# A change to a kernel

A Trainium2 kernel in raw Bass. Each change is traced through the code before it is run; then its result is given, and at the end why.

## The inputs

From the reference program:

~~~python
D_MODEL = 1024
BATCH = 1
SEQ = 1024
DEPTH = 2
HEAD_DIM = 128
HEADS_PER_GROUP = 4
ATT_PATTERNS = ((128, 1), (512, 4), (2048, 16))
N_GROUPS = 3
N_ATT_HEADS = N_GROUPS * HEADS_PER_GROUP
ATT_QKV_WIDTH = N_ATT_HEADS * HEAD_DIM
ATT_OUT_WIDTH = HEADS_PER_GROUP * HEAD_DIM
ATT_BLOCK = 64
NEG_INF = -1e30
LRU_WIDTH = D_MODEL
LRU_BLOCKS = 4
LRU_BLOCK_WIDTH = LRU_WIDTH // LRU_BLOCKS
CONV_WIDTH = 4
CONV_LEFT = 2
RG_C = 8.0
NORM_EPS = 1e-6
IN_WIDTH = 3 * ATT_QKV_WIDTH + ATT_OUT_WIDTH + 2 * LRU_WIDTH + 2 * D_MODEL
kernel_name = "hybrid_dilated_attn_rglru_encoder"
_drawn_inputs = setup_inputs
def setup_inputs(seed: int = 0) -> dict:
    key = jax.random.key(seed)
    ks = jax.random.split(key, 16)
    f32 = jnp.float32
    nrm = lambda k, shp, scale: jax.random.normal(k, shp, f32) * scale
    a_init = jax.random.uniform(ks[11], (DEPTH, 2, LRU_WIDTH), f32, 0.9, 0.999)
    p0 = a_init ** (1.0 / RG_C)
    return {
        "x": nrm(ks[0], (BATCH, SEQ, D_MODEL), 1.0),
        "norm_g": 1.0 + nrm(ks[1], (DEPTH, D_MODEL), 0.1),
        "w_in": nrm(ks[2], (DEPTH, D_MODEL, IN_WIDTH), D_MODEL ** -0.5),
        "b_gate": nrm(ks[3], (DEPTH, 2 * D_MODEL), 0.1),
        "conv_w": nrm(ks[4], (DEPTH, CONV_WIDTH, LRU_WIDTH), CONV_WIDTH ** -0.5),
        "conv_b": nrm(ks[5], (DEPTH, LRU_WIDTH), 0.05),
        "rg_w_a": nrm(ks[6], (DEPTH, 2, LRU_BLOCKS, LRU_BLOCK_WIDTH, LRU_BLOCK_WIDTH), LRU_BLOCK_WIDTH ** -0.5),
        "rg_b_a": nrm(ks[7], (DEPTH, 2, LRU_WIDTH), 0.1),
        "rg_w_x": nrm(ks[8], (DEPTH, 2, LRU_BLOCKS, LRU_BLOCK_WIDTH, LRU_BLOCK_WIDTH), LRU_BLOCK_WIDTH ** -0.5),
        "rg_b_x": nrm(ks[9], (DEPTH, 2, LRU_WIDTH), 0.1),
        "rg_lam": jnp.log(p0) - jnp.log1p(-p0),
        "w_o_att": nrm(ks[12], (DEPTH, ATT_OUT_WIDTH, D_MODEL), ATT_OUT_WIDTH ** -0.5),
        "w_o_lru": nrm(ks[13], (DEPTH, LRU_WIDTH, D_MODEL), LRU_WIDTH ** -0.5),
        "w_out": nrm(ks[14], (DEPTH, D_MODEL, D_MODEL), D_MODEL ** -0.5),
        "final_g": 1.0 + nrm(ks[15], (D_MODEL,), 0.1),
    }
def setup_inputs(seed=0):
    import zlib
    import numpy as np
    out = dict(_drawn_inputs(seed))
    spreads = {}
    factors = {'rg_b_a': 5.793, 'rg_b_x': 3.164}
    for name, (base, spread) in spreads.items():
        noise = np.random.default_rng([zlib.crc32(name.encode()), seed]).standard_normal(out[name].shape)
        drawn = base * np.exp(spread * noise) if base else spread * noise
        out[name] = __import__('jax').numpy.asarray(drawn.astype(out[name].dtype))
    for name, factor in factors.items():
        out[name] = (out[name] * factor).astype(out[name].dtype)
    return out
~~~

## The kernel

This version passes the check below. Parts that the changes do not touch are left out, as marked.

~~~python
from contextlib import ExitStack
import numpy as np
import concourse.bass as bass
from concourse import mybir
ALU = mybir.AluOpType
ACT = mybir.ActivationFunctionType
F32 = mybir.dt.float32
F32R = mybir.dt.float32r
P = 128
D_MODEL, SEQ, DEPTH = 1024, 1024, 2
KT = D_MODEL // P
HALF = 512
HEADS_PER_GROUP, N_GROUPS, HEAD_DIM = 4, 3, 128
# ... lines 14 to 16 left out
DILATION = (1, 4, 16)
WINDOW_HALF = 64
BLOCKS, BLOCK_W, CONV_W = 4, 256, 4
TPB = BLOCK_W // P
# ... lines 21 to 27 stand in the diff
def phases(**n):
    return {name: n.get(name, 0) for name, _ in PHASES}
JOBS = phases(PRE=2, LRU=6, LRUL=8, LMIX=4, LMIXL=4, QK=2, ATT=10, ATTL=10, AMIX=4, AMIXL=2, WOUT=2, WOUTL=2)
N_JOBS = sum(JOBS[name] * times for name, times in PHASES)
class Count:
    def __init__(self, sem, per, head=0, by=1):
        self.sem, self.per, self.head, self.by = sem, per, head, by
# ... lines 35 to 39 left out
    def after(self, l, phase, i, k):
        return (l * self.layer + i * self.per[phase] + (self.start[phase] + k)) * self.by + self.head
# ... lines 42 to 59 left out
N_STATS = 24
SCORES_AT, VT_AT, PT_AT = [0, 6, 11], [4, 9, 13], 15
# ... lines 62 to 67 stand in the diff
    x = lambda b: [("w_in", x_at + (TPB * b + t) * P) for t in range(TPB)]
    gate = lambda which, m: ("w_in", gate_at + which * D_MODEL + m * P)
# ... lines 70 to 79 left out
        jobs += [qkv(0, 0, h + 1), qkv(1, 0, h + 1)] if h + 1 < HEADS_PER_GROUP else [gate(0, 0), gate(0, 1)]
    for i in range(KT // 2):
# ... lines 82 to 88 stand in the diff
            names[0] += 1
            return ctx.enter_context(nc.semaphore(name))
        def count(name, head=0, by=1, **per):
            return Count(sem(name), phases(**per), head, by)
        def counts(name, head=0, by=1, **per):
            return Count(sem(name), per, head, by)
        half_jobs = {name: n // 2 for name, n in JOBS.items()}
        dense = dict(JOBS, LRU=4, LRUL=6)
        raw_in = [counts(f"raw_in{p}", by=16, **half_jobs) for p in range(2)]
        w_hi = counts("w_hi", **JOBS)
        w_lo = counts("w_lo", head=2, **JOBS)
# ... lines 100 to 117 stand in the diff
        xl_dve = count("xl_dve", PRE=KT // 2)
        xl_pool = count("xl_pool", PRE=KT // 2)
        fin_ready = sem("fin_ready")
        x_kept = count("x_kept", by=16, PRE=KT)
# ... lines 122 to 128 stand in the diff
        decay_ready = count("decay_ready", LRU=4, LRUL=4)
        half_decay = count("half_decay", LRU=4, LRUL=4)
# ... lines 131 to 150 left out
        asm_start = count("asm_start", ATT=1, ATTL=1)
        ya_hi = count("ya_hi", ATT=1, ATTL=1)
# ... lines 153 to 159 stand in the diff
        out_done = sem("out_done")
        KB = 1024
        base = (nc.sbuf_base + 63) // 64 * 64
        at = [base]
        def place(name, shape, dtype=F32, offset=None):
            size = int(np.prod(shape[1:])) * 4
            if offset is None:
                offset = at[0]
                at[0] += (size + 31) // 32 * 32
            assert offset + size <= nc.sbuf_usable_end, (name, offset + size)
            return nc.alloc_sbuf_tensor_at(name, shape, dtype, offset=offset)
# ... lines 171 to 174 left out
        wh = place("wh", [P, 2, KT * P], F32R)
        wl = place("wl", [P, 2, KT * P], F32R)
        xh = place("xh", [P, KT, SEQ], F32R)
        xl = place("xl", [P, KT, SEQ], F32R)
        m_at = region(32)
        stream = place("stream", [P, KT, SEQ], offset=m_at)
# ... lines 181 to 184 left out
        y_at = region(64)
        yh = place("yh", [P, KT, SEQ], F32R, offset=y_at)
        yl = place("yl", [P, KT, SEQ], F32R, offset=y_at + 32 * KB)
        yah = place("yah", [P, ATT_KT, SEQ], F32R, offset=y_at)
# ... lines 189 to 194 stand in the diff
        root1 = place("root1", [P, 2, SEQ], offset=t_at + 16 * KB)
        gated1 = place("gated1", [P, 2, SEQ], offset=t_at + 24 * KB)
# ... lines 197 to 199 left out
        vT = place("vT", [P, SEQ], offset=t_at + 8 * KB)
        pT = place("pT", [P, 3, HALF], offset=t_at + 12 * KB)
# ... lines 202 to 213 stand in the diff
        par_all = place("par_all", [P, DEPTH, N_PAR])
        par = place("par", [P, N_PAR])
# ... lines 216 to 222 stand in the diff
        rowmax = place("rowmax", [P, N_STATS])
# ... lines 224 to 227 left out
        pair = [ctx.enter_context(nc.psum_tensor(f"pair{n}", [P, SEQ], F32)) for n in range(4)]
# ... lines 229 to 234 left out
        def hold(engine, semaphore, value):
            if not isinstance(value, int):
                value = engine.to_reg(value)
            engine.wait_ge(started, 1)
            engine.wait_ge(semaphore, value)
        def one(i):
            return slice(i, i + 1) if isinstance(i, int) else bass.ds(i, 1)
        def col(table, i):
            return table[:, one(i)]
        def tile_of(tensor, i):
            return tensor[:, i, :] if isinstance(i, int) else tensor[:, bass.ds(i, 1), :].rearrange("p a s -> p (a s)")
# ... lines 246 to 267 left out
            return ap.rearrange("p (j b n) -> p j b n", b=2, j=8)
# ... lines 269 to 279 stand in the diff
                j = l * N_JOBS + i * JOBS[phase] + (start + k)
                hold(sp, w_lo.sem, w_lo.after(l, phase, i, k - 1))
                src = blocks[j] if isinstance(j, int) else blocks[bass.ds(j, 1)].rearrange("a p c -> (a p) c")
                sp.dma_start(raw[:, k % 2, 0:width], src[:, 0:width]).then_inc(raw_in[k % 2].sem, 16)
            def keep_stream(l):
                hold(sp, sumsq_step.sem, sumsq_step.after(l, "PRE", 0, 0))
                for n in range(KT):
                    sp.dma_start(kept[n], stream[:, n, :]).then_inc(x_kept.sem, 16)
            def load_old(l, phase, i):
                for p in range(2):
                    if phase == "WOUT":
                        hold(sp, pair_free[p].sem, pair_free[p].after(l, phase, i, 0))
# ... lines 292 to 372 left out
            for n in range(KT):
                sp.wait_ge(fin_ready, n + 1)
                sp.dma_start(outT[n], stream[:, n, :]).then_inc(out_done, 16)
            sp.wait_ge(out_done, 16 * KT)
        @block.scalar
        def _(act):
            def split_hi(l, phase, i, k, width=KT * P):
                r = raw_in[k % 2]
                act.wait_ge(r.sem, r.after(l, phase, i, k // 2 + 1))
# ... lines 382 to 402 stand in the diff
            def rec_tanh(l, phase, i, b, o):
# ... lines 404 to 408 left out
                act.activation(to[:, t, :], pair[q][:], ACT.Tanh, scale=0.5, bias=col(half, bias_at))\
                    .then_inc(pair_free[q].sem, 1)
            def rec_decay(l, phase, i, b, d):
                root = (root0, root1)[d]
                for t in range(2):
                    q = (2 + d * 4 + t * 2) % 4
                    act.wait_ge(pair_free[q].sem, pair_free[q].after(l, phase, i, RG_FREES[d * 4 + t * 2]))
# ... lines 416 to 432 left out
            def merge_gate(l, branch, m, p):
                act.activation(tile_of(stream, m) if branch else gate[:, p, :], pair[p][:], ACT.Tanh, scale=0.5,
                               bias=col(half, m + (HALF_GATT, HALF_GLRU)[branch])).then_inc(pair_free[p].sem, 1)
# ... lines 436 to 524 left out
            def attention(l, phase, h, last):
# ... lines 526 to 547 left out
                else:
# ... lines 549 to 551 left out
                    split_next(l, phase, h, 1)
# ... lines 553 to 581 stand in the diff
                lru(l, "LRUL", 0, 3, True)
# ... lines 583 to 601 left out
                split_merged(l, 7)
                with act.Fori(0, 3) as i:
# ... lines 604 to 613 stand in the diff
            pool.memset(ones[:], 1.0).then_inc(w_lo.sem, 1)
            pool.memset(negmax[:], 0.0).then_inc(started, 1)
            def low(to, full, high, signal):
                pool.tensor_tensor(to, full, high.bitcast(F32), ALU.subtract).then_inc(signal.sem, 1)
            def split_lo(l, phase, i, k, width=KT * P):
                pool.wait_ge(w_hi.sem, w_hi.after(l, phase, i, k + 1))
                low(wl[:, k % 2, 0:width], raw[:, k % 2, 0:width], wh[:, k % 2, 0:width], w_lo)
# ... lines 621 to 629 left out
            def lru(l, phase, i, b, last):
                for k in range(2, 6):
                    split_lo(l, phase, i, k)
                if last:
                    for k in (6, 7):
                        split_lo(l, phase, i, k)
                    split_lo(l, "LMIX", 0, 0)
                else:
                    for t in range(2):
                        split_next(l, phase, i, t)
                        low_xc(l, phase, i, b + 1, t)
                for t in range(2):
# ... lines 642 to 665 stand in the diff
                lru(l, "LRUL", 0, 3, True)
# ... lines 667 to 685 left out
                with pool.Fori(0, 3) as i:
                    for k in (2, 3):
# ... lines 688 to 697 stand in the diff
                        add_square(p, sq_ready.after(l, "WOUT", i, p + 1), sumsq_step.after(l, "WOUT", i, p))
# ... lines 699 to 701 left out
        def _(dve):
            for n, s in enumerate([pair_free[0], pair_free[1], pair_free[2], pair_free[3], bank_free[0], bank_free[1],
# ... lines 704 to 711 stand in the diff
                                  rinv[:].unsqueeze(2).broadcast_to([P, KT, P]), ALU.mult).then_inc(norm_step.sem, 1)
# ... lines 713 to 741 stand in the diff
                                              op1=ALU.max))
                step(dve.tensor_scalar(lam_t[:, 5, :], lam, -1.0, 0.0, ALU.mult, ALU.max))
                dve.wait_ge(lam_exp.sem, lam_exp.after(l, "PRE", 0, 1))
                step(dve.tensor_scalar(lam_t[:, 2, :], lam_t[:, 1, :], 2.0, None, ALU.add))
                step(dve.reciprocal(lam_t[:, 3, :], lam_t[:, 2, :]))
                step(dve.tensor_tensor(lam_t[:, 2, :], lam_t[:, 3, :], lam_t[:, 1, :], ALU.mult))
                step(dve.tensor_tensor(lam_t[:, 3, :], lam_t[:, 2, :], lam_t[:, 2, :], ALU.mult))
                step(dve.tensor_scalar(lam_t[:, 4, :], lam_t[:, 3, :], 1.0 / 17, None, ALU.mult))
                for odd in range(15, 1, -2):
                    step(dve.scalar_tensor_tensor(out=lam_t[:, 4, :], in0=lam_t[:, 4, :], scalar=1.0 / odd,
                                                  in1=lam_t[:, 3, :], op0=ALU.add, op1=ALU.mult))
                step(dve.scalar_tensor_tensor(out=lam_t[:, 4, :], in0=lam_t[:, 4, :], scalar=1.0, in1=lam_t[:, 2, :],
                                              op0=ALU.add, op1=ALU.mult))
                step(dve.scalar_tensor_tensor(out=lam_t[:, 3, :], in0=lam_t[:, 4, :], scalar=2.0, in1=lam_t[:, 5, :],
                                              op0=ALU.mult, op1=ALU.add))
                step(dve.tensor_scalar(decay_k[:], lam_t[:, 3, :], -4.0, None, ALU.mult))
                step(dve.tensor_scalar(half_k[:], lam_t[:, 3, :], 2.0, None, ALU.mult))
                assert n[0] == 20
# ... lines 760 to 774 stand in the diff
                for t in range(2):
                    dve.wait_ge(silu_tanh.sem, silu_tanh.after(l, phase, i, t + 1))
                    dve.scalar_tensor_tensor(out=silu[:, t, :], in0=silu[:, t, :], scalar=1.0, in1=pair[t][:],
                                             op0=ALU.add, op1=ALU.mult).then_inc(pair_free[t].sem, 1)
                for d in range(2):
                    for t in range(2):
                        o = d * 4 + t * 2 + 1
                        q = (2 + o) % 4
                        dve.wait_ge(pair_free[q].sem, pair_free[q].after(l, phase, i, RG_FREES[o]))
                        gated = (gated0, gated1)[d]
                        dve.scalar_tensor_tensor(out=gated[:, t, :], in0=gated[:, t, :], scalar=1.0, in1=xc[:, t, :],
                                                 op0=ALU.add, op1=ALU.mult).then_inc(rec_step.sem, 1)
# ... lines 787 to 853 left out
            def attention(l, phase, h, last):
# ... lines 855 to 879 left out
                token = by_group(2, acc[:])
                dve.tensor_tensor(token, token, in_group(2, pair[3][:]), ALU.add).then_inc(pair_free[3].sem, 1)
                if last:
                    combine(den_in, den_step, l, phase, h, ALU.add)
                dve.wait_ge(pair_free[3].sem, pair_free[3].after(l, phase, h, 2))
                dve.tensor_tensor(acc[:], acc[:], silu_a[:], ALU.mult).then_inc(asm_step.sem, 1)
                dve.wait_ge(asm_step.sem, asm_step.after(l, phase, h, 2))
                dve.wait_ge(rden_in.sem, rden_in.after(l, phase, h, 1))
                dve.tensor_tensor(acc[:], acc[:], rden[:], ALU.mult).then_inc(asm_step.sem, 1)
                dve.wait_ge(ya_hi.sem, ya_hi.after(l, phase, h, 1))
                slot = HEADS_PER_GROUP - 1 if last else h
# ... lines 891 to 910 stand in the diff
                    lru(l, "LRU", b, b, False)
                lru(l, "LRUL", 0, 3, True)
# ... lines 913 to 919 left out
                attention(l, "ATTL", 0, True)
                with dve.Fori(0, 3) as i:
# ... lines 922 to 932 stand in the diff
                for p in range(2):
                    add_residual(l, "WOUTL", 0, p, KT - 2 + p)
            normalise(DEPTH, final=True)
        @block.tensor
        def _(pe):
            def product(out, k, high, low, ks, begin=True, end=True, ready=None):
                for n in ks:
                    if ready:
                        ready(n)
                    columns = slice(n * P, (n + 1) * P)
                    for w, x, first, final in ((wh, high, True, False), (wh, low, False, False), (wl, high, False, True)):
                        for s in range(2):
                            token = slice(s * HALF, (s + 1) * HALF)
                            e = pe.matmul(out[:, token], w[:, k % 2, columns], x[:, n, token],
                                          start=begin and first and n == ks[0],
                                          stop=end and final and n == ks[-1])
                return e
            def dense(l, phase, i, k, use, high=xh, low=xl, tiles=KT, done=None, ready=None):
                pe.wait_ge(w_lo.sem, w_lo.after(l, phase, i, k + 1))
# ... lines 952 to 967 stand in the diff
                pe.wait_ge(w_lo.sem, w_lo.after(l, phase, i, k + 1))
                for t in range(2):
                    for which in range(2):
# ... lines 971 to 973 left out
                        for n in range(TPB):
                            at_w = which * 2 * BLOCK_W + n * BLOCK_W + t * P
                            for w, x, first, final in ((wh, yh, True, False), (wh, yl, False, False),
                                                       (wl, yh, False, True)):
                                for s in range(2):
                                    token = slice(s * HALF, (s + 1) * HALF)
                                    if isinstance(b, int):
                                        moving = x[:, b * TPB + n, token]
                                    else:
                                        moving = x[:, bass.ds(b * TPB + n, 1), token].rearrange("p a s -> p (a s)")
# ... lines 984 to 1000 stand in the diff
                    dense(l, phase, i, k, k // 2 + 1)
# ... lines 1002 to 1004 left out
            def score(l, phase, h, g):
                for n, u in enumerate(UNITS_OF[g]):
                    use = SCORES_AT[g] + n
                    bank_use(l, phase, h, use)
                    for _, kind, idx, column, width, stat in UNITS[u]:
# ... lines 1010 to 1017 left out
                        else:
                            first, end = idx * length, (idx + 1) * length
# ... lines 1020 to 1075 left out
            def attention(l, phase, h, last):
# ... lines 1077 to 1100 left out
                if last:
                    output(l, phase, h, last)
                    dense(l, phase, h, 9, 5)
# ... lines 1104 to 1118 stand in the diff
                    for k in range(2):
# ... lines 1120 to 1126 left out
                hold(pe, pair_free[2].sem, pair_free[2].after(l, "QK", 0, 0))
# ... lines 1128 to 1130 left out
                hold(pe, ya_lo.sem, ya_lo.after(l, "AMIX", 0, 0))
                with pe.Fori(0, 3) as i:
                    for k in range(2):
                        dense(l, "AMIX", i, k, 0, yah, yal, ATT_KT)
                    for k in range(2, 4):
# ... lines 1136 to 1149 stand in the diff
        start[name] = total
# ... lines 1151 to 1158 left out
def _columns(v):
    return v.reshape(-1, KT, P).transpose(2, 0, 1).reshape(P, -1)
def _bias_tables():
# ... lines 1162 to 1168 left out
    for (g, kind), at in BIAS_AT.items():
        delta = np.abs({"mid": mid, "edge": edge, "full": full}[kind])
        for h in range(HEADS_PER_GROUP):
            bias = -slopes[g * HEADS_PER_GROUP + h] * (delta * DILATION[g]).astype(np.float32)
            table[h, :, at:at + delta.shape[1]] = np.where(delta <= WINDOW_HALF, bias, np.float32(MASKED))
    return table
def kernel(x, norm_g, w_in, b_gate, conv_w, conv_b, rg_w_a, rg_b_a, rg_w_x, rg_b_x, rg_lam, w_o_att, w_o_lru, w_out,
# ... lines 1176 to 1181 left out
    blocks = np.zeros((DEPTH * N_JOBS, P, KT * P), np.float32)
    for l in range(DEPTH):
        for j, what in enumerate(job_columns()):
# ... lines 1185 to 1188 left out
            else:
# ... lines 1190 to 1202 stand in the diff
    nc = bacc.Bacc("TRN2", target_bir_lowering=False, num_devices=1, dynamic_dma_scratch_size=1024)
    args = [nc.dram_tensor(name, a.shape, mybir.dt.from_np(a.dtype), kind="ExternalInput").ap()
            for name, a in arrays.items()]
    out = nc.dram_tensor("outT", (KT, P, SEQ), F32, kind="ExternalOutput").ap()
# ... lines 1207 to 1209 left out
~~~

## The check

Each version is built for the chip and then run in the instruction-level simulator with its race detector on. The run must end, and the outputs must be finite and agree with the reference within bounds. A version can fail by a data race, a semaphore race, a deadlock, NaN or inf, wrong values, a read of memory that it has not written, or a refusal by the build. The simulator fills memory that was never written with NaN and refuses most reads of bytes that still belong to an earlier tile.

## Change 1, to the kernel above

~~~diff
--- before.py
+++ after.py
@@ -21,7 +21,7 @@
 EPS = 1e-6
 SCALE = float(HEAD_DIM) ** -0.5
 MASKED = -1e30
-PAR_NORM, PAR_CONV, PAR_CONV_B, PAR_GATE, PAR_RGA, PAR_RGX, PAR_LAM, N_PAR = 0, 8, 40, 48, 64, 80, 96, 112
+PAR_CONV, PAR_CONV_B, PAR_GATE, PAR_RGA, PAR_RGX, PAR_LAM, N_PAR = 0, 32, 40, 56, 72, 88, 104
 HALF_GATT, HALF_GLRU, HALF_RGA, HALF_RGX, N_HALF = 0, 8, 16, 32, 48
 PHASES = (("PRE", 1), ("LRU", 3), ("LRUL", 1), ("LMIX", 2), ("LMIXL", 1), ("QK", 1), ("ATT", 3), ("ATTL", 1),
           ("AMIX", 3), ("AMIXL", 1), ("WOUT", 3), ("WOUTL", 1))
@@ -62,6 +62,9 @@
 BANK_USES = PT_AT + N_UNITS
 BIAS_AT = {(0, "mid"): 0, (0, "edge"): 256, (1, "mid"): 384, (1, "edge"): 640, (2, "full"): 768}
 N_BIAS = 896
+ML_POOL = (3, 6)
+ML_DVE = tuple(m for m in range(KT) if m not in ML_POOL)
+SPREAD_AT = 3
 def job_columns():
     x_at, glru_at = 3 * QKV + ATT_OUT, 3 * QKV + ATT_OUT + D_MODEL
     gate_at = glru_at + D_MODEL
@@ -82,7 +85,7 @@
         jobs += [("w_o_att", (2 * i + t) * P) for t in range(2)]
         jobs += [gate(0, 2 * i + 2), gate(0, 2 * i + 3)] if 2 * i + 2 < KT else []
     return jobs + [("w_out", m * P) for m in range(KT)]
-def build(nc, xT, blocks, params, final_g, bias_table, identity, outT):
+def build(nc, xT, blocks, params, norm_table, bias_table, identity, outT):
     with ExitStack() as ctx:
         names = [0]
         def sem(name):
@@ -100,18 +103,21 @@
         job_done = counts("job_done", **dense)
         rg_done = count("rg_done", LRU=8, LRUL=8)
         norm_done = count("norm_done", PRE=2)
+        x_used = count("x_used", PRE=KT - 1)
         pair_free = [
-            count("pair_free0", head=1, PRE=2, LRU=4, LRUL=5, LMIX=2, LMIXL=2, QK=1, ATT=5, ATTL=5, AMIX=2, AMIXL=1,
+            count("pair_free0", head=1, PRE=1, LRU=4, LRUL=5, LMIX=2, LMIXL=2, QK=1, ATT=5, ATTL=5, AMIX=2, AMIXL=1,
                   WOUT=1, WOUTL=1),
             count("pair_free1", head=1, PRE=1, LRU=4, LRUL=5, LMIX=2, LMIXL=2, QK=1, ATT=6, ATTL=6, AMIX=2, AMIXL=1,
                   WOUT=1, WOUTL=1),
-            count("pair_free2", head=1, LRU=2, LRUL=2),
-            count("pair_free3", head=1, LRU=2, LRUL=2, ATT=2, ATTL=2),
+            count("pair_free2", head=1, PRE=1, LRU=2, LRUL=2),
+            count("pair_free3", head=1, PRE=1, LRU=2, LRUL=2, ATT=2, ATTL=2),
         ]
         bank_free = [count(f"bank_free{n}", head=1, ATT=BANK_USES // 2, ATTL=BANK_USES // 2) for n in range(2)]
         x_in = [sem(f"x_in{n}") for n in range(KT)]
         sq_ready = count("sq_ready", head=KT, WOUT=2, WOUTL=2)
         sumsq_step = count("sumsq_step", head=KT + 1, WOUT=2, WOUTL=2, AMIXL=1)
+        xg_hi = count("xg_hi", head=KT, WOUT=2, WOUTL=2)
+        xg_lo = count("xg_lo", head=KT, WOUT=2, WOUTL=2)
         norm_step = count("norm_step", PRE=2)
         xf_ready = count("xf_ready", PRE=KT)
         xh_ready = count("xh_ready", PRE=KT)
@@ -122,7 +128,8 @@
         par_step = count("par_step", PRE=20)
         lam_exp = count("lam_exp", PRE=1)
         conv_init = count("conv_init", PRE=2, LRU=2)
-        conv_step = count("conv_step", PRE=4, LRU=4)
+        x_scaled = count("x_scaled", PRE=1)
+        conv_step = count("conv_step", PRE=6, LRU=4)
         xc_hi = count("xc_hi", PRE=2, LRU=2)
         xc_lo = count("xc_lo", PRE=2, LRU=2)
         silu_tanh = count("silu_tanh", LRU=2, LRUL=2, ATT=1, ATTL=1)
@@ -153,7 +160,8 @@
         ya_lo = count("ya_lo", ATT=1, ATTL=1)
         mix_done = count("mix_done", AMIX=2, AMIXL=2)
         mh_ready = count("mh_ready", AMIXL=KT)
-        ml_ready = count("ml_ready", AMIXL=KT)
+        ml_dve = count("ml_dve", AMIXL=len(ML_DVE))
+        ml_pool = count("ml_pool", AMIXL=len(ML_POOL))
         xold_in = [count(f"xold_in{p}", by=16, WOUT=1, WOUTL=1) for p in range(2)]
         const_in = sem("const_in")
         started = sem("started")
@@ -189,6 +197,11 @@
         yal = place("yal", [P, ATT_KT, SEQ], F32R, offset=y_at + 16 * KB)
         scores = place("scores", [P, N_UNITS, HALF], offset=y_at + 32 * KB)
         values = place("values", [P, N_GROUPS, KT, P], offset=y_at + 32 * KB + N_UNITS * 2 * KB)
+        mh = place("mh", [P, KT, SEQ], F32R, offset=y_at + 32 * KB)
+        ml = place("ml", [P, KT, SEQ], F32R, offset=y_at)
+        xf = place("xf", [P, 4, SEQ], offset=y_at + 16 * KB)
+        xs = place("xs", [P, 2, SEQ], offset=y_at + 48 * KB)
+        lam_t = place("lam_t", [P, 6, 2 * KT], offset=y_at + 60 * KB)
         t_at = region(32)
         xc = place("xc", [P, 2, SEQ], offset=t_at)
         silu = place("silu", [P, 2, SEQ], offset=t_at + 8 * KB)
@@ -202,12 +215,10 @@
         acc = place("acc", [P, SEQ], offset=t_at + 20 * KB)
         rden = place("rden", [P, SEQ], offset=t_at + 24 * KB)
         silu_a = place("silu_a", [P, SEQ], offset=t_at + 28 * KB)
-        xf = place("xf", [P, 2, SEQ], offset=t_at)
         xold = place("xold", [P, 2, SEQ], offset=t_at + 8 * KB)
         sq = place("sq", [P, 2, SEQ], offset=t_at + 16 * KB)
         sumsq = place("sumsq", [P, SEQ], offset=t_at + 24 * KB)
         diag = place("diag", [P, KT, P], offset=t_at + 28 * KB)
-        lam_t = place("lam_t", [P, 6, 2 * KT], offset=t_at + 8 * KB)
         bias = place("bias", [P, N_BIAS])
         ident = place("ident", [P, P])
         ones = place("ones", [P, P])
@@ -216,7 +227,7 @@
         half = place("half", [P, N_HALF])
         decay_k = place("decay_k", [P, 2 * KT])
         half_k = place("half_k", [P, 2 * KT])
-        gfin = place("gfin", [P, KT])
+        norm_g = place("norm_g", [P, (DEPTH + 1) * KT])
         eps = place("eps", [P, 1])
         rms = place("rms", [P, KT])
         rinv = place("rinv", [P, KT])
@@ -269,11 +280,9 @@
         block = ctx.enter_context(nc.Block())
         @block.sync
         def _(sp):
-            for n in range(KT):
-                sp.dma_start(stream[:, n, :], xT[n]).then_inc(x_in[n], 16)
             sp.dma_start(ident[:], identity).then_inc(const_in, 16)
             sp.dma_start(par_all[:], params).then_inc(const_in, 16)
-            sp.dma_start(gfin[:], final_g).then_inc(const_in, 16)
+            sp.dma_start(norm_g[:], norm_table).then_inc(const_in, 16)
             sp.dma_start(bias[:], bias_table[0]).then_inc(bias_in.sem, 16)
             def load(l, phase, i, k, width=KT * P):
                 start = JOBS_START[phase]
@@ -382,21 +391,29 @@
                 act.activation(wh[:, k % 2, 0:width], raw[:, k % 2, 0:width], ACT.Copy).then_inc(w_hi.sem, 1)
             def job(l, phase, i, k):
                 act.wait_ge(job_done.sem, job_done.after(l, phase, i, k))
-            def normalise(l, final=False):
+            def root_mean_square(l):
                 act.wait_ge(norm_done.sem, norm_done.after(l, "PRE", 0, 1))
-                act.activation(rms[:], pair[0][:, 0:KT], ACT.Sqrt, bias=eps[:], scale=1.0 / D_MODEL)\
-                    .then_inc(pair_free[0].sem, 1)
-                if final:
-                    return
-                for k in range(KT):
-                    act.wait_ge(xf_ready.sem, xf_ready.after(l, "PRE", 0, k + 1))
-                    act.activation(xh[:, k, :], xf[:, k % 2, :], ACT.Copy).then_inc(xh_ready.sem, 1)
+                act.activation(rms[:], pair[2][:, 0:KT], ACT.Sqrt, bias=eps[:], scale=1.0 / D_MODEL)\
+                    .then_inc(pair_free[2].sem, 1)
+            def take_x(l, t):
+                job(l, "PRE", 0, t + 1)
+                act.activation(xs[:, t, :], pair[t][:], ACT.Copy).then_inc(pair_free[t].sem, 1)
+            def xn_hi(l, k):
+                if k < KT - 1:
+                    act.wait_ge(x_used.sem, x_used.after(l, "PRE", 0, k + 1))
+                else:
+                    job(l, "PRE", 0, 2)
+                act.wait_ge(xf_ready.sem, xf_ready.after(l, "PRE", 0, k + 1))
+                act.activation(xh[:, k, :], xf[:, k % 4, :], ACT.Copy).then_inc(xh_ready.sem, 1)
             def start_conv(l, phase, i, b, t):
                 c = b * TPB + t
-                act.activation(xc[:, t, :], pair[t][:], ACT.Identity, scale=col(par, c + (PAR_CONV + 2 * KT)),
+                act.activation(xc[:, t, :], xs[:, t, :] if phase == "PRE" else pair[t][:], ACT.Identity, scale=col(par, c + (PAR_CONV + 2 * KT)),
                                bias=col(par, c + PAR_CONV_B)).then_inc(conv_init.sem, 1)
             def split_xc(l, phase, i, b, t, frees):
-                act.wait_ge(pair_free[t].sem, pair_free[t].after(l, phase, i, frees))
+                if phase == "PRE":
+                    act.wait_ge(conv_step.sem, conv_step.after(l, phase, i, 3 * t + 3))
+                else:
+                    act.wait_ge(pair_free[t].sem, pair_free[t].after(l, phase, i, frees))
                 act.activation(tile_of(yh, b * TPB + t), xc[:, t, :], ACT.Copy).then_inc(xc_hi.sem, 1)
             def square(tile, p, step, n):
                 act.activation(sq[:, p, :], tile, ACT.Square).then_inc(sq_ready.sem, 1)
@@ -553,29 +570,44 @@
                     assemble(l, phase, h)
             def split_merged(l, m):
                 act.wait_ge(mix_done.sem, mix_done.after(l, "AMIX", 0, m + 1))
-                act.activation(xh[:, m, :], stream[:, m, :], ACT.Copy, scale=0.5).then_inc(mh_ready.sem, 1)
-            def square_new(l, phase, i, p, n):
+                act.activation(mh[:, m, :], stream[:, m, :], ACT.Copy).then_inc(mh_ready.sem, 1)
+            def gain_hi(tile, n, gain):
+                act.activation(tile_of(xh, n), tile, ACT.Copy, scale=col(norm_g, gain)).then_inc(xg_hi.sem, 1)
+            def take_new(l, phase, i, p, n):
                 act.wait_ge(pair_free[p].sem, pair_free[p].after(l, phase, i, 1))
+                gain_hi(tile_of(stream, n), n, l * KT + (KT + n))
                 act.wait_ge(sumsq_step.sem, sumsq_step.after(l, phase, i, p - 1))
                 square(tile_of(stream, n), p, sq_ready, n)
             for n in range(KT):
+                act.dma_start(stream[:, n, :], xT[n]).then_inc(x_in[n], 16)
+            act.wait_ge(const_in, 48)
+            for n in range(KT):
                 act.wait_ge(x_in[n], 16)
+                gain_hi(stream[:, n, :], n, n)
                 if n >= 2:
                     act.wait_ge(sumsq_step.sem, n)
                 square(stream[:, n, :], n % 2, sq_ready, n)
-            act.wait_ge(const_in, 48)
             with act.Fori(0, DEPTH) as l:
                 split_hi(l, "PRE", 0, 0)
                 split_hi(l, "PRE", 0, 1)
-                normalise(l)
                 act.wait_ge(par_step.sem, par_step.after(l, "PRE", 0, 3))
                 act.activation(lam_t[:, 1, :], lam_t[:, 0, :], ACT.Exp, scale=-1.0).then_inc(lam_exp.sem, 1)
+                take_x(l, 0)
+                split_hi(l, "LRU", 0, 0)
+                root_mean_square(l)
                 act.wait_ge(par_step.sem, par_step.after(l, "PRE", 0, 20))
+                for k in range(KT):
+                    xn_hi(l, k)
+                    if k == 1:
+                        act.wait_ge(x_scaled.sem, x_scaled.after(l, "PRE", 0, 1))
+                        start_conv(l, "PRE", 0, 0, 0)
+                    if k == 3:
+                        take_x(l, 1)
+                        split_hi(l, "LRU", 0, 1)
+                act.wait_ge(pair_free[3].sem, pair_free[3].after(l, "PRE", 0, 1))
+                start_conv(l, "PRE", 0, 0, 1)
                 for t in range(2):
-                    job(l, "PRE", 0, t + 1)
-                    start_conv(l, "PRE", 0, 0, t)
-                    split_hi(l, "LRU", 0, t)
-                    split_xc(l, "PRE", 0, 0, t, (2, 1)[t])
+                    split_xc(l, "PRE", 0, 0, t, 0)
                 act.wait_ge(x_kept.sem, x_kept.after(l, "PRE", 0, KT))
                 with act.Fori(0, 3) as b:
                     lru(l, "LRU", b, b, False)
@@ -604,10 +636,10 @@
                     for p in range(2):
                         job(l, "WOUT", i, p + 1)
                         split_next(l, "WOUT", i, p)
-                        square_new(l, "WOUT", i, p, i * 2 + p)
+                        take_new(l, "WOUT", i, p, i * 2 + p)
                 for p in range(2):
-                    square_new(l, "WOUTL", 0, p, KT - 2 + p)
-            normalise(DEPTH, final=True)
+                    take_new(l, "WOUTL", 0, p, KT - 2 + p)
+            root_mean_square(DEPTH)
         @block.gpsimd
         def _(pool):
             pool.memset(eps[:], EPS).then_inc(w_lo.sem, 1)
@@ -642,24 +674,23 @@
                     low_y(l, phase, i, b, t)
                 if last:
                     split_lo(l, "LMIX", 0, 1)
-            def clear_sum(value):
+            def clear_sum():
                 pool.memset(sumsq[:], 0.0).then_inc(sumsq_step.sem, 1)
-                pool.wait_ge(sumsq_step.sem, value)
             def add_square(p, have, prior):
                 pool.wait_ge(sq_ready.sem, have)
                 pool.wait_ge(sumsq_step.sem, prior)
                 pool.tensor_tensor(sumsq[:], sumsq[:], sq[:, p, :], ALU.add).then_inc(sumsq_step.sem, 1)
-            clear_sum(1)
-            for n in range(KT):
-                add_square(n % 2, n + 1, n + 1)
+            clear_sum()
             with pool.Fori(0, DEPTH) as l:
                 split_lo(l, "PRE", 0, 0)
                 split_lo(l, "PRE", 0, 1)
+                split_lo(l, "LRU", 0, 0)
                 for k in range(1, KT, 2):
                     pool.wait_ge(xh_ready.sem, xh_ready.after(l, "PRE", 0, k + 1))
-                    low(xl[:, k, :], xf[:, 1, :], xh[:, k, :], xl_pool)
+                    low(xl[:, k, :], xf[:, k % 4, :], xh[:, k, :], xl_pool)
+                    if k == 3:
+                        split_lo(l, "LRU", 0, 1)
                 for t in range(2):
-                    split_lo(l, "LRU", 0, t)
                     low_xc(l, "PRE", 0, 0, t)
                 with pool.Fori(0, 3) as b:
                     lru(l, "LRU", b, b, False)
@@ -688,10 +719,14 @@
                         split_lo(l, "AMIX", i, k)
                     for k in (0, 1):
                         split_next(l, "AMIX", i, k, ATT_OUT)
-                hold(pool, mix_done.sem, mix_done.after(l, "AMIXL", 0, 1))
-                clear_sum(sumsq_step.after(l, "AMIXL", 0, 1))
-                for k in (0, 1):
-                    split_lo(l, "WOUT", 0, k)
+                split_lo(l, "WOUT", 0, 0)
+                hold(pool, job_done.sem, job_done.after(l, "AMIXL", 0, 2))
+                for n, m in enumerate(ML_POOL):
+                    pool.wait_ge(mh_ready.sem, mh_ready.after(l, "AMIXL", 0, m + 1))
+                    low(ml[:, m, :], stream[:, m, :], mh[:, m, :], ml_pool)
+                    if n == 0:
+                        split_lo(l, "WOUT", 0, 1)
+                clear_sum()
                 with pool.Fori(0, 3) as i:
                     for p in range(2):
                         split_next(l, "WOUT", i, p)
@@ -704,8 +739,12 @@
                                    y_lo, asm_step]):
                 dve.memset(rowmax[:, n:n + 1], 0.0).then_inc(s.sem, 1)
             dve.wait_ge(const_in, 48)
+            def gain_lo(tile, n, gain):
+                dve.scalar_tensor_tensor(out=tile_of(xl, n), in0=tile, scalar=col(norm_g, gain),
+                                         in1=tile_of(xh, n).bitcast(F32), op0=ALU.mult, op1=ALU.subtract)\
+                    .then_inc(xg_lo.sem, 1)
             def normalise(l, final=False):
-                dve.wait_ge(pair_free[0].sem, pair_free[0].after(l, "PRE", 0, 1))
+                dve.wait_ge(pair_free[2].sem, pair_free[2].after(l, "PRE", 0, 1))
                 dve.reciprocal(rinv[:], rms[:]).then_inc(norm_step.sem, 1)
                 dve.wait_ge(norm_step.sem, norm_step.after(l, "PRE", 0, 1))
                 dve.tensor_tensor(diag[:], ident[:].unsqueeze(1).broadcast_to([P, KT, P]),
@@ -713,29 +752,32 @@
                 dve.wait_ge(norm_done.sem, norm_done.after(l, "PRE", 0, 2))
                 if final:
                     for k in range(KT):
-                        dve.scalar_tensor_tensor(out=stream[:, k, :], in0=stream[:, k, :], scalar=gfin[:, k:k + 1],
-                                                 in1=pair[1][:], op0=ALU.mult, op1=ALU.mult).then_inc(fin_ready, 1)
+                        dve.scalar_tensor_tensor(out=stream[:, k, :], in0=stream[:, k, :],
+                                                 scalar=col(norm_g, DEPTH * KT + k), in1=pair[3][:],
+                                                 op0=ALU.mult, op1=ALU.mult).then_inc(fin_ready, 1)
                     return
-                dve.wait_ge(par_step.sem, par_step.after(l, "PRE", 0, 1))
-                for k in range(KT + 1):
-                    if k < KT:
-                        if k == 3 or k == 5 or k == 7:
-                            dve.wait_ge(xl_pool.sem, xl_pool.after(l, "PRE", 0, k // 2))
-                        elif k % 2 == 0 and k:
-                            dve.wait_ge(xl_dve.sem, xl_dve.after(l, "PRE", 0, k // 2))
-                        dve.scalar_tensor_tensor(out=xf[:, k % 2, :], in0=stream[:, k, :],
-                                                 scalar=par[:, PAR_NORM + k:PAR_NORM + k + 1], in1=pair[1][:],
-                                                 op0=ALU.mult, op1=ALU.mult).then_inc(xf_ready.sem, 1)
-                    if k % 2 == 1:
+                dve.wait_ge(pair_free[0].sem, pair_free[0].after(l, "PRE", 0, 1))
+                dve.tensor_tensor(xs[:, 0, :], xs[:, 0, :], pair[3][:], ALU.mult).then_inc(x_scaled.sem, 1)
+                for k in range(KT):
+                    if k >= 4 and k % 2:
+                        dve.wait_ge(xl_pool.sem, xl_pool.after(l, "PRE", 0, k // 2 - 1))
+                    elif k >= 4:
+                        dve.wait_ge(xl_dve.sem, xl_dve.after(l, "PRE", 0, k // 2 - 1))
+                    dve.scalar_tensor_tensor(out=xf[:, k % 4, :], in0=stream[:, k, :], scalar=col(norm_g, l * KT + k),
+                                             in1=pair[3][:], op0=ALU.mult, op1=ALU.mult).then_inc(xf_ready.sem, 1)
+                    if k % 2:
                         dve.wait_ge(xh_ready.sem, xh_ready.after(l, "PRE", 0, k))
-                        dve.tensor_tensor(xl[:, k - 1, :], xf[:, 0, :], xh[:, k - 1, :].bitcast(F32), ALU.subtract)\
-                            .then_inc(xl_dve.sem, 1)
+                        dve.tensor_tensor(xl[:, k - 1, :], xf[:, (k - 1) % 4, :], xh[:, k - 1, :].bitcast(F32),
+                                          ALU.subtract).then_inc(xl_dve.sem, 1)
+                dve.wait_ge(pair_free[1].sem, pair_free[1].after(l, "PRE", 0, 1))
+                dve.tensor_tensor(xs[:, 1, :], xs[:, 1, :], pair[3][:], ALU.mult).then_inc(pair_free[3].sem, 1)
             def prepare(l):
                 n = [1]
                 def step(instruction):
                     instruction.then_inc(par_step.sem, 1)
                     n[0] += 1
                     dve.wait_ge(par_step.sem, par_step.after(l, "PRE", 0, n[0]))
+                dve.wait_ge(par_step.sem, par_step.after(l, "PRE", 0, 1))
                 lam = par[:, PAR_LAM:PAR_LAM + 2 * KT]
                 step(dve.tensor_scalar(half[:], par[:, PAR_GATE:PAR_GATE + N_HALF], 0.5, None, ALU.mult))
                 step(dve.scalar_tensor_tensor(out=lam_t[:, 0, :], in0=lam, scalar=-1.0, in1=lam, op0=ALU.mult,
@@ -760,15 +802,17 @@
             def conv(l, phase, i, b, t):
                 c = b * TPB + t
                 dve.wait_ge(conv_init.sem, conv_init.after(l, phase, i, t + 1))
+                taken = phase == "PRE"
+                x = xs[:, t, :] if taken else pair[t][:]
                 for n, tap in enumerate((0, 1, 3)):
                     shift = tap - 2
                     lo, hi = max(0, -shift), SEQ - max(0, shift)
                     if n:
-                        dve.wait_ge(conv_step.sem, conv_step.after(l, phase, i, 2 * t + n))
-                    dve.scalar_tensor_tensor(out=xc[:, t, lo:hi], in0=pair[t][:, lo + shift:hi + shift],
+                        dve.wait_ge(conv_step.sem, conv_step.after(l, phase, i, (3 if taken else 2) * t + n))
+                    dve.scalar_tensor_tensor(out=xc[:, t, lo:hi], in0=x[:, lo + shift:hi + shift],
                                              scalar=col(par, c + (PAR_CONV + tap * KT)), in1=xc[:, t, lo:hi],
                                              op0=ALU.mult, op1=ALU.add)\
-                        .then_inc((conv_step, conv_step, pair_free[t])[n].sem, 1)
+                        .then_inc((conv_step, conv_step, conv_step if taken else pair_free[t])[n].sem, 1)
             def lru(l, phase, i, b, last):
                 def after(k):
                     dve.wait_ge(rec_step.sem, rec_step.after(l, phase, i, k))
@@ -891,20 +935,27 @@
                 dve.scalar_tensor_tensor(out=tile_of(yal, slot), in0=acc[:], scalar=0.5,
                                          in1=tile_of(yah, slot).bitcast(F32), op0=ALU.mult, op1=ALU.subtract)\
                     .then_inc(ya_lo.sem, 1)
-            def split_merged(l, m):
+            def merged_lo(l, m):
                 dve.wait_ge(mh_ready.sem, mh_ready.after(l, "AMIXL", 0, m + 1))
-                dve.scalar_tensor_tensor(out=xl[:, m, :], in0=stream[:, m, :], scalar=0.5,
-                                         in1=xh[:, m, :].bitcast(F32), op0=ALU.mult, op1=ALU.subtract)\
-                    .then_inc(ml_ready.sem, 1)
+                dve.tensor_tensor(ml[:, m, :], stream[:, m, :], mh[:, m, :].bitcast(F32), ALU.subtract)\
+                    .then_inc(ml_dve.sem, 1)
             def add_residual(l, phase, i, p, n):
                 dve.wait_ge(job_done.sem, job_done.after(l, phase, i, p + 1))
                 dve.wait_ge(xold_in[p].sem, xold_in[p].after(l, phase, i, 1))
-                dve.tensor_tensor(tile_of(stream, n), xold[:, p, :], pair[p][:], ALU.add)\
-                    .then_inc(pair_free[p].sem, 1)
+                dve.scalar_tensor_tensor(out=tile_of(stream, n), in0=pair[p][:], scalar=0.5, in1=xold[:, p, :],
+                                         op0=ALU.mult, op1=ALU.add).then_inc(pair_free[p].sem, 1)
+                dve.wait_ge(xg_hi.sem, xg_hi.after(l, phase, i, p + 1))
+                gain_lo(tile_of(stream, n), n, l * KT + (KT + n))
+            for n in range(KT):
+                dve.wait_ge(xg_hi.sem, n + 1)
+                gain_lo(stream[:, n, :], n, n)
+                dve.wait_ge(sq_ready.sem, n + 1)
+                dve.wait_ge(sumsq_step.sem, n + 1)
+                dve.tensor_tensor(sumsq[:], sumsq[:], sq[:, n % 2, :], ALU.add).then_inc(sumsq_step.sem, 1)
             with dve.Fori(0, DEPTH) as l:
                 dve.tensor_copy(par[:], tile_of(par_all, l)).then_inc(par_step.sem, 1)
+                prepare(l)
                 normalise(l)
-                prepare(l)
                 for t in range(2):
                     conv(l, "PRE", 0, 0, t)
                 with dve.Fori(0, 3) as b:
@@ -922,11 +973,9 @@
                     for p in range(2):
                         mix_att(l, "AMIX", i, p, i * 2 + p)
                 for p in range(2):
-                    for m in range(3 * p, 3 * p + 3):
-                        split_merged(l, m)
                     mix_att(l, "AMIXL", 0, p, KT - 2 + p)
-                split_merged(l, 6)
-                split_merged(l, 7)
+                for m in ML_DVE:
+                    merged_lo(l, m)
                 with dve.Fori(0, 3) as i:
                     for p in range(2):
                         add_residual(l, "WOUT", i, p, i * 2 + p)
@@ -952,16 +1001,19 @@
                 q = pair_free[k % 2]
                 pe.wait_ge(q.sem, q.after(l, phase, i, use))
                 product(pair[k % 2], k, high, low, range(tiles), ready=ready).then_inc(job_done.sem, 1)
-            def normalise(l):
+            def sum_squares(l):
                 pe.wait_ge(sumsq_step.sem, sumsq_step.after(l, "PRE", 0, 0))
-                pe.wait_ge(pair_free[0].sem, pair_free[0].after(l, "PRE", 0, 0))
+                for n in range(2):
+                    pe.wait_ge(bank_free[n].sem, bank_free[n].after(l, "PRE", 0, 0))
+                pe.wait_ge(pair_free[2].sem, pair_free[2].after(l, "PRE", 0, 0))
                 for n in range(KT):
-                    e = pe.matmul(pair[0][:, n:n + 1], sumsq[:, n * P:(n + 1) * P], ones[:, 0:1], start=True, stop=True)
+                    e = pe.matmul(pair[2][:, n:n + 1], sumsq[:, n * P:(n + 1) * P], ones[:, 0:1], start=True, stop=True)
                 e.then_inc(norm_done.sem, 1)
+            def spread_inverse(l):
                 pe.wait_ge(norm_step.sem, norm_step.after(l, "PRE", 0, 2))
-                pe.wait_ge(pair_free[1].sem, pair_free[1].after(l, "PRE", 0, 0))
+                pe.wait_ge(pair_free[3].sem, pair_free[3].after(l, "PRE", 0, 0))
                 for n in range(KT):
-                    e = pe.matmul(pair[1][:, n * P:(n + 1) * P], ones[:], diag[:, n, :], start=True, stop=True)
+                    e = pe.matmul(pair[3][:, n * P:(n + 1) * P], ones[:], diag[:, n, :], start=True, stop=True)
                 e.then_inc(norm_done.sem, 1)
             def rg(l, phase, i, b, d):
                 k = 2 + d
@@ -984,17 +1036,13 @@
                                     e = pe.matmul(pair[(2 + o) % 4][:, token], w[:, k % 2, at_w:at_w + P], moving,
                                                   start=first and n == 0, stop=final and n == TPB - 1)
                         e.then_inc(rg_done.sem, 1)
-            def lru(l, phase, i, b, last):
+            def lru(l, phase, i, b, last, ready=None):
                 for k in range(2):
-                    dense(l, phase, i, k, 0)
+                    dense(l, phase, i, k, 0, ready=ready if k == 0 else None)
                 if last:
                     pe.wait_ge(xc_lo.sem, xc_lo.after(l, "LRUL", 0, 0))
                 else:
                     pe.wait_ge(xc_lo.sem, xc_lo.after(l, phase, i, 0))
-                if last or isinstance(b, int):
-                    pass
-                for n in range(2):
-                    pe.wait_ge(bank_free[n].sem, bank_free[n].after(l, "PRE", 0, 0))
                 rg(l, phase, i, b, 0)
                 rg(l, phase, i, b, 1)
                 for k in range(4, JOBS[phase]):
@@ -1104,15 +1152,38 @@
                 else:
                     dense(l, phase, h, 9, 4)
                     output(l, phase, h, last)
+            def out_job(l, i):
+                pe.wait_ge(w_lo.sem, w_lo.after(l, "WOUT", i, 1))
+                pe.wait_ge(pair_free[0].sem, pair_free[0].after(l, "WOUT", i, 0))
+                for w, x in ((wh, mh), (wl, mh), (wh, ml)):
+                    for n in range(KT):
+                        if x is ml:
+                            ready, at = (ml_pool, ML_POOL) if n in ML_POOL else (ml_dve, ML_DVE)
+                            pe.wait_ge(ready.sem, ready.after(l, "AMIXL", 0, at.index(n) + 1))
+                        elif w is wh:
+                            pe.wait_ge(mh_ready.sem, mh_ready.after(l, "AMIXL", 0, n + 1))
+                        for s in range(2):
+                            token = slice(s * HALF, (s + 1) * HALF)
+                            e = pe.matmul(pair[0][:, token], w[:, 0, n * P:(n + 1) * P], x[:, n, token],
+                                          start=w is wh and x is mh and n == 0, stop=x is ml and n == KT - 1)
+                e.then_inc(job_done.sem, 1)
             with pe.Fori(0, DEPTH) as l:
-                normalise(l)
+                def xg_ready(n):
+                    pe.wait_ge(xg_lo.sem, xg_lo.after(l, "PRE", 0, n + 1 - KT))
                 def xn_ready(n):
                     s = (xl_dve, xl_pool)[n % 2]
                     pe.wait_ge(s.sem, s.after(l, "PRE", 0, n // 2 + 1))
-                dense(l, "PRE", 0, 0, 1, ready=xn_ready)
-                dense(l, "PRE", 0, 1, 0)
+                dense(l, "PRE", 0, 0, 0, ready=xg_ready)
+                sum_squares(l)
+                pe.wait_ge(w_lo.sem, w_lo.after(l, "PRE", 0, 2))
+                pe.wait_ge(pair_free[1].sem, pair_free[1].after(l, "PRE", 0, 0))
+                for n in range(KT):
+                    if n == SPREAD_AT:
+                        spread_inverse(l)
+                    product(pair[1], 1, xh, xl, [n], begin=n == 0, end=n == KT - 1)\
+                        .then_inc((job_done if n == KT - 1 else x_used).sem, 1)
                 with pe.Fori(0, 3) as b:
-                    lru(l, "LRU", b, b, False)
+                    lru(l, "LRU", b, b, False, xn_ready)
                 lru(l, "LRUL", 0, 3, True)
                 hold(pe, y_lo.sem, y_lo.after(l, "LMIX", 0, 0))
                 with pe.Fori(0, 2) as i:
@@ -1136,14 +1207,13 @@
                         dense(l, "AMIX", i, k, 1)
                 for k in range(2):
                     dense(l, "AMIXL", 0, k, 0, yah, yal, ATT_KT)
-                def merged_ready(n):
-                    pe.wait_ge(ml_ready.sem, ml_ready.after(l, "AMIXL", 0, n + 1))
                 with pe.Fori(0, 3) as i:
-                    for k in range(2):
-                        dense(l, "WOUT", i, k, 0, ready=merged_ready if k == 0 else None)
+                    out_job(l, i)
+                    dense(l, "WOUT", i, 1, 0, mh, ml)
                 for k in range(2):
-                    dense(l, "WOUTL", 0, k, 0)
-            normalise(DEPTH)
+                    dense(l, "WOUTL", 0, k, 0, mh, ml)
+            sum_squares(DEPTH)
+            spread_inverse(DEPTH)
 def _starts(per):
     start, total = {}, 0
     for name, times in PHASES:
@@ -1190,13 +1260,13 @@
                 part = _block(named[what[0]][l][:, what[1]:what[1] + P])
                 blocks[l * N_JOBS + j, :, 0:part.shape[1]] = part
     params = np.stack([np.concatenate([_columns(np.asarray(v)[l]) for v in
-                                       (norm_g, conv_w, conv_b, b_gate, rg_b_a, rg_b_x, rg_lam)], axis=1)
+                                       (conv_w, conv_b, b_gate, rg_b_a, rg_b_x, rg_lam)], axis=1)
                        for l in range(DEPTH)], axis=1)
     arrays = {
         "xT": np.ascontiguousarray(np.asarray(x)[0].T).reshape(KT, P, SEQ),
         "blocks": blocks,
         "params": np.ascontiguousarray(params),
-        "final_g": np.ascontiguousarray(_columns(np.asarray(final_g))),
+        "norm_table": np.ascontiguousarray(_columns(np.concatenate([np.asarray(norm_g), np.asarray(final_g)[None]]))),
         "bias_table": _bias_tables(),
         "identity": np.eye(P, dtype=np.float32),
     }
~~~

### Trace

1. Hunks in order.
   - The `PAR_*` columns drop the norm; `N_PAR` goes from 112 to 104.
   - `ML_POOL`, `ML_DVE` and `SPREAD_AT` are new.
   - Counters: `x_used`, `xg_hi`, `xg_lo`, `x_scaled`, `ml_dve` and `ml_pool` are new; `pair_free0..3` and `conv_step` are re-counted.
   - Placements: `mh` at y+32K, `ml` at y, `xf` at y+16K, `xs` at y+48K, `lam_t` at y+60K; `gfin` becomes `norm_g`.
   - Input loads of x move to the ACT queue.
   - ACT: `gain_hi` fills `xh` with x·g, `take_x` copies the first products to `xs`, `xn_hi` later overwrites `xh`.
   - Pool: it clears `sumsq` without a wait, and makes the odd `xl` tiles and `ml` tiles 3 and 6.
   - DVE: `gain_lo`, first squares sum, scaling of `xs`, `merged_lo`, `add_residual` with 0.5.
   - PE: `sum_squares`, `spread_inverse`, the PRE products before the norm, `out_job`.
   - Host: `params` and `norm_table`.

2. Parameters. Widths are conv_w 32, conv_b 8, gate 16, rga 16, rgx 16, lam 16: starts 0, 32, 40, 56, 72, 88, end 104. They match. `HALF_*` starts at the gate: 0, 8, 16, 32, 48 in all. `norm_table` is [3,1024] through `_columns`, giving [P,24], and column l*8+n is norm_g[l]. For l=1, `take_new` and `gain_lo` use l*KT+KT+n = 16..23, inside the table. Closed.

3. Algebra. The PRE product is W·(g·x); it is multiplied by `pair[3]`, the rsqrt spread over tokens, so `xs` is W·xn. `mh`+`ml` equals the unscaled stream, and `add_residual` takes 0.5 of the product. The old code put 0.5 in the split. Equal.

4. `pair_free` counts for PRE. pair0: only `take_x(0)`, 1. pair1: `take_x(1)`, 1. pair2: `root_mean_square`, 1. pair3: DVE's scaling of `xs[:,1]`, 1. These match PRE=1. Old pair0 had 2 (rms and conv). Heads of 1 come from the DVE memsets. Each layer, `dense(PRE,0,0,0)` waits pair0 after 0 and product 1 waits pair1 after 0. Closed.

5. Final `sum_squares(DEPTH)` waits sumsq_step after(DEPTH,"PRE",0,0) = 2·layer+head. Per layer: WOUT 2×3 + WOUTL 2 + AMIXL 1 = 9; head KT+1 = 9. Pool's first clear is 1 and DVE's eight adds bring 9. Layer 0's PRE wait is 9, met.

6. Is the clear ordered with the first add? Initially DVE waits sumsq_step ≥ n+1; n=0 needs 1, the Pool clear. In the loop, `clear_sum()` lost its wait. `add_square(p, sq_ready..., sumsq_step.after(l,"WOUT",i,p))` waits before the add: the WOUT start comes after AMIXL's 1, so i=0,p=0 needs the clear counted. Closed by that line. The clear must also follow PE's read of `sumsq`, long before, and it overlays t+24K, which `rden`, `gated1` use. Pool waits job_done AMIXL 2 beforehand, which PE issues after every attention use of `rden`; DVE reads of `rden` precede `ya_lo`, which PE holds on. Closed.

7. ACT's `take_new` order: square waits sumsq_step.after(l,phase,i,p-1). For i=0,p=0 this is the start less 1, which drops the AMIXL clear and is met; the `sq` slot 0 then is at t+16K, over `root1`, old attention buffers. Its earlier readers finished before `pair_free` for WOUT. Startup: n≥2 waits sumsq_step ≥ n; slot n%2 was read by add n-2, which makes the value n. Correct.

8. Startup `gain_hi` needs `norm_g`: ACT waits const_in 48, three loads of 16. DVE does too. ACT's own DMA issue precedes the wait, and x_in waits follow. DVE's `gain_lo` reads `stream[n]` after xg_hi ≥ n+1, which follows x_in on ACT. Ordered transitively.

9. `gain_hi` in WOUT writes `xh[n]` while PE runs WOUT. Products now read `mh`/`ml`, so `xh`, `xl` are free after AMIX's `dense(...,1)` with xh. Job AMIXL=2 uses `yah` and `yal`. Since job_done of WOUT came later, closed. `take_new` reads `stream[n]` after pair_free.after(...,1), DVE's increment. DVE waits xg_hi.after(l,phase,i,p+1) before `gain_lo`. The head KT plus 8 per layer: `xg_lo.after(l,"PRE",0,n+1-KT)` is l·8+8+n+1-8 = 8l+n+1. Right for both layers.

10. `mh` at y+32K..64K and `ml` at y..32K, with `yah` at y..16K and `yal` y+16..32K. `mh` overlays `scores` and `values`, whose PE reads precede `ya_lo`; ACT's `split_merged` waits mix_done, after AMIX products. `ml` overwrites `yah`,`yal`, read by PE until AMIXL k=1. Pool waits job_done AMIXL 2. Does DVE? `mix_att(l,"AMIXL",0,1,7)` precedes `merged_lo` and its body is left out; it consumes pair 1 of job k=1, so a wait on that product is implied, and `mh_ready` for m=0 alone would not order it. The consumption of the second product is what orders it.

11. `xf` at y+16..32K, `xs` y+48..56K, `lam_t` y+60..63K at PRE. In layer 1, `ml` tiles 4-7 fill y+16..32K and `mh` tiles 4,5,7 the others. Does DVE's `prepare(1)` write `lam_t` while PE still reads `mh[7]`? `add_residual` WOUTL p=1 waits job_done 2 of WOUTL, the last PE read of `mh`, and `prepare` follows on DVE. ACT's `take_x(1,0)` comes after job PRE 1. Closed. `par[:]` copied over: ACT and DVE readers of the previous layer have finished by then.

12. `xs`/`xf` against `yh`,`yl`: yh is y..32K, so `xf` sits over `yh` tiles 4-7 and `xs` over `yl` tiles 4,5. `split_xc(PRE)` and Pool's `low_xc` write tiles 0 and 1 only: y..8K and y+32..40K. `lru` b=0 writes 2,3. Tile 4 of `yh` is written at b=1's lookahead for b+1=2, after PE consumed `xl` tiles, hence after `xf` reads. Closed.

13. `xn_hi` overwrites `xh[k]` while PE's second product still reads. k<7 waits x_used k+1, where each single-tile product increments x_used; k=7 waits job 2. x_used is PRE=7, matching n=0..6. DVE and Pool write `xl[k]` after xh_ready, so after it too.

14. Is there a cycle? PE reaches n=3 and runs `spread_inverse`, waiting norm_step 2 from DVE. DVE needs pair_free2 from rms on ACT, which runs after `take_x(0)` and `split_hi(LRU 0)`. That split needs `raw` and `wh` slot 0: SP's load waits w_lo, PRE 0 done; `wh` slot 0 is free after job PRE 1. ACT's wait for x_used 1..3 is met before n=3. At k=3 ACT needs x_used 4, given by n=3's product after the spread. `xf` arrives from DVE after norm_done 2. DVE's scaling of `xs[0]` waits pair_free0, done. At k=1 ACT waits x_scaled, earlier on DVE. `take_x(1)` at k=3 waits job 2; PE proceeds without ACT. DVE at k=5 waits xl_pool 1, Pool's k=1; Pool's `split_lo(LRU,0)` precedes it and is fed. Pool k=3 then `split_lo(LRU,1)` fed by ACT after `take_x(1)`. DVE k=7 waits xl_pool 2, k=3's low, before that split. No cycle.

15. ACT's start: `lam_t[1]` needs par_step 3, DVE's `prepare` before `normalise`; DVE waits lam_exp. `prepare` first waits par_step 1. Count 20 unchanged. In layer 0, DVE's startup adds wait on ACT squares only. Fine.

16. `lru(..., xn_ready)` in the Fori uses PRE counts independent of b: met after the first trip. PE's removed bank_free waits moved to `sum_squares`: rg writes pairs 2,3 later than those. Does `spread_inverse(3)` need them? Same PE queue, after. Legality: GPSIMD subtracts SBUF only; `norm_g` scalar is [P,1]; `add_residual` has one PSUM tensor. The ACT scale is a column.

17. conv PRE: steps 0..5, waits 3t+n, `split_xc` waits 3t+3. DVE conv t=1 waits conv_init 2, from ACT after pair_free3. `split_xc(0)` follows `start_conv(1)`, no cycle. LRU use restarts after PRE's 6 increments. `low_xc` on Pool is left out but driven by xc_hi. ML counts: 6 and 2, with `at.index`.

18. Forecast: the riskiest new access is `ml` over `yah`/`yal` from DVE, closed by DVE's preceding use of the second AMIXL product, and on Pool by job_done 2. No fault was followed to an end, so the version should pass, with residual risk in unseen `mix_att` and preload lines.

Verdict before the run: it passes the check (chance of passing: 73 in 100).

### Result

The version passed the check.

## Why change 1 passed

A near version failed with a data race:

~~~text
RaceCondition: Single-core race (core 0)
READ(par_90) without proper synchronization with prior op WRITE(par_90) which is DVE instruction #25, but this READ is only synchronized with DVE instructions through #22.
Prior Instruction I-3027 : DVE TensorCopy out=[dt.float32@par_90_set:[[104, 128], [1, 104]]] in=[dt.float32@par_all_89_set:R[DVE_tmp_3032][[208, 128], [1, 104]]]  update:S[par_step]++1
[cut]
~~~

From that version to this one:

~~~diff
--- before.py
+++ after.py
@@ -778,4 +778,5 @@
                     n[0] += 1
                     dve.wait_ge(par_step.sem, par_step.after(l, "PRE", 0, n[0]))
+                dve.wait_ge(par_step.sem, par_step.after(l, "PRE", 0, 1))
                 lam = par[:, PAR_LAM:PAR_LAM + 2 * KT]
                 step(dve.tensor_scalar(half[:], par[:, PAR_GATE:PAR_GATE + N_HALF], 0.5, None, ALU.mult))
~~~

`par` is where this change could most easily have broken. DVE fills it with `dve.tensor_copy(par[:], tile_of(par_all, l)).then_inc(par_step.sem, 1)`. The first DVE reader is now the step `dve.tensor_scalar(half[:], par[:, PAR_GATE:PAR_GATE + N_HALF], ...)` in `prepare`.

In the kernel before the change, `normalise` ran first and contained `dve.wait_ge(par_step.sem, par_step.after(l, "PRE", 0, 1))`, so `prepare` inherited that wait. The change calls `prepare(l)` before `normalise(l)` and drops the wait from `normalise`. The same wait at the head of `prepare` takes its place.

The near version lacks only that line. Its message says a READ of `par_90` is not synchronised with its write, DVE instruction #25, the TensorCopy I-3027, but only through #22. It does not name the reader; the `half` step is likely, because `step` waits only after issuing its instruction, and that wait (n = 2) covers the copy for everything later.

The deciding rule is in the message and in the Trainium skill's VectorE page: queue order on that engine does not make a read after write safe, and a semaphore wait does. That page measured stale reads on trn2; this pair on a chip is not run.

The trace in hindsight. The forecast was right. Step 15 carries the deciding line: "`prepare` first waits par_step 1". It lists the wait in a count check, and never says that the wait was moved from `normalise` or that the copy and the `half` step are a same-engine read after write. The reason was therefore only partly reached.

Step 11 is false where it puts "`lam_t` y+60..63K": 6 × 16 floats are 384 bytes, from y+60 KB, inside `mh` tile 7. Its conclusion stands.

Step 15 is also false where it says that DVE's startup adds "wait on ACT squares only". Each add also has `dve.wait_ge(sumsq_step.sem, n + 1)`, which for n = 0 waits for Pool's clear, as step 6 says. Step 1 lists `pair_free0..3` as re-counted, but the `pair_free1` lines are unchanged. Neither slip alters the forecast.

Step 10 rested on the left-out body of `mix_att`, and steps 12 and 17 partly on left-out lines of `lru` and `low_xc`. The pass settles, for the simulator, the doubts over `ml` on `yah` and `yal` and over a cycle between PE, ACT, DVE and Pool.

To carry over. When a VectorE block that reads a buffer is moved ahead of the block that held the wait on that buffer's write, check that the wait comes before the new first read, even when the writer is on the same engine.
